# A change to a kernel

A Trainium2 kernel in Tile. Each change is traced through the code before it is run; then its result is given, and at the end why.

## The inputs

From the reference program:

~~~python
D_MODEL = 1024
BATCH = 1
SEQ = 2048
DEPTH = 1
NORM_EPS = 1e-6
HG_KDIM = 128
HG_VDIM = 128
HG_HEADS = (D_MODEL // 2) // HG_VDIM
HG_FDIM = HG_HEADS * HG_KDIM
HG_WIDTH = HG_HEADS * HG_VDIM
HG_CHUNK = 64
RW_HEAD = 64
RW_WIDTH = D_MODEL // 2
RW_HEADS = RW_WIDTH // RW_HEAD
RW_DECAY_LORA = 32
RW_AAA_LORA = 32
RW_GATE_LORA = 96
RW_SHIFT_COLS = 3 * RW_WIDTH + RW_DECAY_LORA + RW_AAA_LORA + RW_GATE_LORA
RW_GN_EPS = 64e-5
RW_SPLITS = (RW_WIDTH, 2 * RW_WIDTH, 3 * RW_WIDTH, 3 * RW_WIDTH + RW_DECAY_LORA,
             3 * RW_WIDTH + RW_DECAY_LORA + RW_AAA_LORA)
IN_SPLITS = (HG_FDIM, 2 * HG_FDIM, 2 * HG_FDIM + HG_WIDTH, 2 * HG_FDIM + 2 * HG_WIDTH,
             2 * HG_FDIM + 2 * HG_WIDTH + RW_SHIFT_COLS)
IN_COLS = 2 * HG_FDIM + 2 * HG_WIDTH + RW_SHIFT_COLS + 2 * D_MODEL
N_GROUPS = 4
EXPERTS_PER_GROUP = 8
N_EXPERTS = N_GROUPS * EXPERTS_PER_GROUP
TOP_K = 2
D_FF_EXPERT = 512
MOE_BLOCK = 128
~~~

The reference program's inputs, by name, type and shape:

~~~text
x: float32 [1, 2048, 1024]
c: float32 [1, 1024]
ada_w: float32 [1, 1024, 6144]
ada_b: float32 [1, 6144]
norm1_g: float32 [1, 1024]
w_in: float32 [1, 1024, 5792]
hg_lb: float32 [2, 512]
hg_norm_g: float32 [1, 512]
rw_mu: float32 [1, 1696]
rw_w0: float32 [1, 512]
rw_w2: float32 [1, 32, 512]
rw_a0: float32 [1, 512]
rw_a2: float32 [1, 32, 512]
rw_g2: float32 [1, 96, 512]
rw_kk: float32 [1, 512]
rw_ka: float32 [1, 512]
rw_rk: float32 [1, 8, 64]
rw_gn_w: float32 [1, 512]
rw_gn_b: float32 [1, 512]
w_proj_a: float32 [1, 512, 1024]
w_proj_b: float32 [1, 512, 1024]
w_out: float32 [1, 1024, 1024]
norm2_g: float32 [1, 1024]
router_g_w: float32 [1, 1024, 4]
router_g_b: float32 [1, 4]
router_e_w: float32 [1, 1024, 32]
router_e_b: float32 [1, 32]
exp_w_gate: float32 [1, 32, 1024, 512]
exp_w_up: float32 [1, 32, 1024, 512]
exp_w_down: float32 [1, 32, 512, 1024]
final_g: float32 [1024]
~~~

## The kernel

This version passes the check below. Parts that the changes do not touch are left out, as marked.

~~~python
import numpy as np
from contextlib import ExitStack
import concourse.bass as bass
import concourse.tile as tile
from concourse import mybir
FP = mybir.dt.float32
FR = mybir.dt.float32r
I32 = mybir.dt.int32
U8 = mybir.dt.uint8
AF = mybir.ActivationFunctionType
OP = mybir.AluOpType
AX = mybir.AxisListType
PSUM = bass.MemoryType.PSUM
DRAM = bass.MemoryType.DRAM
S_, D_ = 2048, 1024
TB = 128
WS = [[0, 7, 7], [0, 8, 8], [0, 4, 4], [0, 4, 4]]
HP = [16,16,12]
AHEAD = 5000
MS = [[0, 0, 6], [0, 0, 18]]
ADA_PE = ((0, 2), (0, 5))
EXTRA = 32
ENGINES = [mybir.EngineType.PE, mybir.EngineType.DVE, mybir.EngineType.Activation, mybir.EngineType.SP, mybir.EngineType.Pool]
ADAF = lambda s, a: s + a
GROUPS = [(0, 4), (4, 4), (8, 4), (12, 2), (14, 1), (15, 1)]
NBL = TB // 64 * 16
RQ = 128 // NBL
NI = 32 // RQ
EXPC = 0.6065306597126334
ASIDE = 65664
def bc(ap, shape):
    return ap.to_broadcast(shape)
class Ctx:
    pass
def make_consts(k):
    nc, cp = k.nc, k.cp
    with k.tc.tile_pool(name="ctmp", bufs=1) as tp:
        t_ = lambda n, dt=FP: tp.tile([128, 128], dt, name=n)
        c_ = lambda n, dt=FP, pool=cp: pool.tile([128, 128], dt, name=n)
# ... lines 40 to 65 left out
    k.mhalf = k.rc.tile([128, 8], FP, name="mhalf")
    nc.vector.memset(k.mhalf, -0.5)
    k.Msum = k.rc.tile([128, 32], FP, name="Msum")
    nc.vector.memset(k.Msum, 0.0)
def rsqrt_small(k, out, ssum, scale, eps, n, tag):
    nc = k.nc
    t = k.sm.tile([128, n], FP, name=tag)
    nc.vector.tensor_scalar(t, ssum, scale, eps, op0=OP.mult, op1=OP.add)
    nc.gpsimd.tensor_tensor(out, t, k.mhalf[:, :n], OP.pow)
def rw_consts(k, I):
    nc, cp = k.nc, k.cp
    k.rs64 = cp.tile([128, TB // 64, 64], FP, name="rs64")
    nc.gpsimd.memset(k.rs64, 1.0)
    nc.gpsimd.memset(k.rs64[:, :, 0:1], 0.0)
    k.hind = cp.tile([128, 2], FP, name="hind")
# ... lines 81 to 83 left out
    def col(name, src):
        t = cp.tile([128, 4], FP, name=name)
        nc.sync.dma_start(t, src.rearrange("(m p) -> p m", p=128))
        return t
# ... lines 88 to 91 left out
    k.kam = cp.tile([128, 4], FP, name="kam")
# ... lines 93 to 97 left out
    raws = k.wk.tile([128, 4, TB], FP, name="t1").rearrange("p m t -> p (m t)")
    for i, n in enumerate(("rw_w2", "rw_a2")):
        raw = raws[32 * i:32 * i + 32]
        nc.sync.dma_start(raw, I[n][0])
        t = cp.tile([96, 512], FR, name=n)
# ... lines 103 to 106 left out
    k.g2 = cp.tile([128, 512], FP, name="g2")
    nc.vector.memset(k.g2[0:32], 0.0)
    nc.sync.dma_start(k.g2[32:128], I['rw_g2'][0])
    k.rkw = cp.tile([128, 4, 128], FP, name="rkw")
    for m in range(4):
        nc.vector.tensor_scalar(k.rkw[:, m], k.hone, k.rkc[:, m:m + 1], None, op0=OP.mult)
    k.E0 = cp.tile([128, NI, 32], FP, name="E0")
    e = k.wk.tile([128, NI, 32], FP, name="Pl", bufs=1)
# ... lines 115 to 118 left out
    k.iv = [cp.tile([128, TB // 64, 8], FP, name=f"iv{j}") for j in range(2)]
    for t in k.iv:
        nc.vector.memset(t, 1.0)
    k.Sbd = cp.tile([128, 4, 128], FP, name="Sbd")
    nc.vector.memset(k.Sbd, 0.0)
def hp(tc, on):
    return tc.high_priority(offset=AHEAD) if on else ExitStack()
def rw_prep(k, b):
    nc = k.nc
    NC = TB // 64
    g, off = divmod(b * TB, 512)
    wk, w2p, ps = k.wk, k.wk2, k.ps
    P = wk.tile([128, 14, TB], FP, name="rwin")
    nc.sync.dma_start(P, k.RWP[g][:, :, off:off + TB].rearrange("m p t -> p m t"))
    r_, k_, v_ = P[:, 0:4], P[:, 4:8], P[:, 8:12]
    X, Y = P[:, 12], P[:, 13]
    f4 = [128, 4, TB]
    th = X[0:32]; nc.scalar.activation(th, th, AF.Tanh)
    sY = w2p.tile([128, TB], FP, name="sY", bufs=2); nc.scalar.activation(sY, Y, AF.Tanh, scale=0.5)
    nc.gpsimd.tensor_scalar(sY, sY, 0.5, 0.5, op0=OP.mult, op1=OP.add)
    nc.gpsimd.memset(sY[0:32], 0.0)
    sw = wk.tile(f4, FP, name="t1"); a = wk.tile(f4, FP, name="t2")
    S = wk.tile([96, 2, TB], FR, name="S")
# ... lines 142 to 145 left out
    for i, (bias, dst) in enumerate(((k.w0, sw), (k.a0, a))):
        pt = ps.tile(f4, FP, name="rp")
# ... lines 148 to 152 left out
    cs = wk.tile(f4, FP, name="t3")
# ... lines 154 to 156 left out
    Gm = wk.tile(f4, FP, name="Gm"); IG = wk.tile(f4, FP, name="t1")
    nc.scalar.activation(Gm, cs, AF.Exp, scale=-EXPC)
    nc.scalar.activation(IG, cs, AF.Exp, scale=EXPC)
    GE = w2p.tile([128, 4, NC], FP, name="GE", bufs=2)
    nc.gpsimd.tensor_scalar(GE.rearrange("p m c -> p (m c)"), c16(Gm)[:, :, 63], 1.0, 0.0, op0=OP.mult, op1=OP.add)
    kkr = wk.tile(f4, FP, name="t3")
    nc.gpsimd.tensor_tensor(kkr, k_, k.kkc[:, :, None].to_broadcast(f4), OP.mult)
    AR = w2p.tile([128, 4, NC, 128], FP, name="AR", bufs=2); BK = wk.tile([128, 4, NC, 128], FP, name="BK")
    c4 = lambda t: t.rearrange("p m (c t) -> p m c t", t=64)
    sq = BK.rearrange("p m c x -> p (m c x)")[:, 0:4 * TB].rearrange("p (m t) -> p m t", t=TB); nc.scalar.activation(sq, kkr, AF.Square)
    pt = ps.tile(f4, FP, name="rp")
# ... lines 168 to 185 left out
    Nd = k.dr.tile([2, NC * 8, 32, 32], FP, name="Nd")
    Gs = []
    for c in range(NC):
        Gc = w2p.tile([128, 2, 4, 128], FP, name="Gc", bufs=4)
        pts = [ps.tile([128, 4, 128], FP, name=n) for n in ("rp", "ht")]
# ... lines 191 to 193 left out
        for hp, pt in enumerate(pts):
# ... lines 195 to 200 left out
    Nl = wk.tile([128, 32, 32], FP, name="Nl")
# ... lines 202 to 205 left out
    Pl = wk.tile([128, NI, 32], FP, name="Pl")
    nc.gpsimd.tensor_scalar(Pl, k.E0, 1.0, 0.0, op0=OP.mult, op1=OP.add)
    pr = wk.tile([128, NI * 32], FP, name="pr")
# ... lines 209 to 213 left out
    Pd = k.dr.tile([2, NC * 8, 32, 32], FP, name="Pd")
# ... lines 215 to 217 left out
    Pa = w2p.tile([64, NC * 8, 32], FP, name="Pa", bufs=2)
    for hf in range(2):
        nc.sync.dma_start(Pa[hf * 32:hf * 32 + 32], Pd[hf].rearrange("x s t -> s x t"))
    BT = []
    for c in range(NC):
        pt = ps.tile([128, 512], FP, name="rp")
        for m in range(4):
            nc.tensor.transpose(pt[:, m * 128:(m + 1) * 128], BK[:, m, c, :], k.ident)
        t = w2p.tile([128, 4, 128], FP, name="BT", bufs=4)
# ... lines 227 to 229 left out
    UV = []
    for c2 in range(NC // 2):
        pt = ps.tile([128, 512], FP, name="rp")
        for m in range(4):
            nc.tensor.transpose(pt[:, m * 128:(m + 1) * 128], v_[:, m, c2 * 128:(c2 + 1) * 128], k.ident)
        for j in range(2):
            u = w2p.tile([128, 512], FP, name="UV", bufs=4)
# ... lines 237 to 240 left out
    bon = w2p.tile(f4, FP, name="bon", bufs=2)
    pt = ps.tile(f4, FP, name="rp")
# ... lines 243 to 246 left out
def rw_chain(k, b, prep):
    nc = k.nc
    NC = TB // 64
# ... lines 250 to 252 left out
    for c in range(NC):
        Gc, u = Gs[c], UV[c]
        xy = ps.tile([128, 512], FP, name="xy")
        px = ps.tile([128, 512], FP, name="px")
        R = wk.tile([64, 512], FP, name="R")
# ... lines 258 to 273 left out
        sp = ps.tile([128, 4, 128], FP, name="px")
# ... lines 275 to 282 left out
        if c % 2 == 0:
            Yb = wk.tile([128, 8, 64], FP, name="Yb")
# ... lines 285 to 287 left out
def rw_out(k, b, c2, Yb, bon, sY):
    nc, wk, ps = k.nc, k.wk, k.ps
    f = [128, 8, 64]
    sm = k.sm.tile([128, 8], FP, name="gs")
    nc.vector.tensor_reduce(sm, Yb, AX.X, OP.add)
    nc.vector.scalar_tensor_tensor(Yb, sm[:, :, None].to_broadcast(f), -1.0 / 64, Yb, op0=OP.mult, op1=OP.add)
    sq = wk.tile(f, FP, name="ysq")
    nc.scalar.activation(sq, Yb, AF.Square)
    s2 = k.sm.tile([128, 8], FP, name="gs2")
    nc.vector.tensor_reduce(s2, sq, AX.X, OP.add)
    rs = k.sm.tile([128, 8], FP, name="grs")
    rsqrt_small(k, rs, s2, 1.0 / 64, 64e-5, 8, "rst_r")
    nc.vector.tensor_tensor(sq, Yb, rs[:, :, None].to_broadcast(f), OP.mult)
    pt = ps.tile([128, 4, 128], FP, name="px")
# ... lines 302 to 304 left out
    ob = wk.tile([128, 4, 128], FP, name="Yb")
# ... lines 306 to 309 left out
    gt = ps.tile([128, 4, 128], FP, name="px")
# ... lines 311 to 316 left out
def hg_consts(k, I):
    nc, cp = k.nc, k.cp
    t = k.wk.tile([128, 4, TB], FP, name="t2")[:, 0, 0:8].rearrange("p (l h) -> p l h", l=2)
    nc.sync.dma_start(t, I['hg_lb'].rearrange("l (h p) -> p l h", p=128))
    k.hng = cp.tile([128, 4], FP, name="hng")
    nc.sync.dma_start(k.hng, I['hg_norm_g'][0].rearrange("(h p) -> p h", p=128))
    mx = cp.tile([128, 4], FP, name="lmx")
    nc.vector.tensor_tensor(mx, t[:, 0], t[:, 1], OP.max)
    e = cp.tile([128, 2, 4], FP, name="lbe")
    nc.vector.tensor_tensor(e, t, mx[:, None, :].to_broadcast([128, 2, 4]), OP.subtract)
    nc.scalar.activation(e, e, AF.Exp)
    s = cp.tile([128, 4], FP, name="lbs")
    nc.vector.tensor_tensor(s, e[:, 0], e[:, 1], OP.add)
    nc.vector.reciprocal(s, s)
    k.lb = cp.tile([128, 4], FP, name="lb")
    nc.vector.tensor_tensor(k.lb, e[:, 0], s, OP.mult)
    k.olb = cp.tile([128, 4], FP, name="olb")
    nc.vector.tensor_scalar(k.olb, k.lb, -1.0, 1.0, op0=OP.mult, op1=OP.add)
    k.nolb = cp.tile([128, 4], FP, name="nolb")
    nc.vector.tensor_scalar(k.nolb, k.olb, -0.5, None, op0=OP.mult)
    k.holb = cp.tile([128, 4], FP, name="holb")
    nc.vector.tensor_scalar(k.holb, k.olb, 0.5, None, op0=OP.mult)
    nc.vector.tensor_scalar(k.hng, k.hng, 0.5, None, op0=OP.mult)
    k.Shg = cp.tile([128, 4, 128], FP, name="Shg")
    nc.vector.memset(k.Shg, 0.0)
def hg_block(k, b):
    nc = k.nc
    NC = TB // 128
    g, off = divmod(b * TB, 512)
    wk, w2p, ps = k.hk, k.hk2, k.ps
    P = w2p.tile([128, 16, TB], FP, name="hgin", bufs=1)
# ... lines 348 to 351 left out
    def turned(name, src, ts):
        pt = ps.tile([128, 4, 128], FP, name="ht")
        for h in range(4):
            nc.tensor.transpose(pt[:, h], src[:, h, ts], k.ident)
        t = wk.tile([128, 4, 128], FP, name=name)
        nc.scalar.copy(t, pt)
        return t
    t = wk.tile(f4, FP, name="h1"); qs = wk.tile(f4, FP, name="qs")
    nc.scalar.activation(t, q_, AF.Tanh, scale=0.5)
    nc.vector.scalar_tensor_tensor(qs, t, 1.0, q_, op0=OP.add, op1=OP.mult)
    t2 = wk.tile(f4, FP, name="h2"); gs = w2p.tile(f4, FP, name="gs_")
    nc.scalar.activation(t2, g_, AF.Tanh, scale=0.5)
    nc.vector.scalar_tensor_tensor(gs, t2, 1.0, g_, op0=OP.add, op1=OP.mult)
    for h in range(4):
        nc.gpsimd.tensor_scalar(gs[:, h], gs[:, h], k.hng[:, h:h + 1], 0.0, op0=OP.mult, op1=OP.add)
    sf = wk.tile(f4, FP, name="h1")
    nc.scalar.activation(sf, f_, AF.Sigmoid)
    kf = wk.tile(f4, FP, name="kf"); ff = wk.tile(f4, FP, name="h2")
# ... lines 370 to 374 left out
    l2 = wk.tile(f4, FP, name="h1")
# ... lines 376 to 379 left out
    lf = wk.tile(f4, FP, name="lf")
    nc.vector.tensor_tensor(lf, ff, l2, OP.add)
    cum = wk.tile(f4, FP, name="cum")
# ... lines 383 to 387 left out
    for c in range(NC):
        s = w2p.tile([128, 4, 128], FP, name="scT", bufs=NC + 1)
        nc.gpsimd.memset(s, 0.0)
        sc.append(s)
    for b_ in (64, 32, 16, 8, 4, 2, 1):
        nb = 4 * TB // (2 * b_)
        vw = lambda t_: fl(t_).rearrange("p (n x) -> p n x", x=2 * b_)
        if b_ > 1:
            E = wk.tile(f4, FP, name="h1")
# ... lines 397 to 399 left out
            Xq = wk.tile(f4, FP, name="Xq")
# ... lines 401 to 403 left out
        else:
            Ep = wk.tile([128, nb, 2], FP, name="h1")
            nc.scalar.activation(Ep[:, :, 0], vw(lf)[:, :, 1], AF.Exp, scale=-0.5)
            nc.scalar.activation(Ep[:, :, 1], vw(lf)[:, :, 1], AF.Exp, scale=0.5)
            Xq = wk.tile(f4, FP, name="Xq"); Xk = wk.tile(f4, FP, name="h2")
# ... lines 409 to 411 left out
        for c in range(NC):
            pt = ps.tile([128, 4, 128], FP, name="hl", bufs=1)
# ... lines 414 to 434 left out
    E = wk.tile(f4, FP, name="h1")
    nc.scalar.activation(E, cum, AF.Exp)
    dl = k.sm.tile([128, 4, NC], FP, name="dl")
    nc.gpsimd.tensor_scalar(dl.rearrange("p h c -> p (h c)"), c8(E)[:, :, 127], 1.0, 0.0, op0=OP.mult, op1=OP.add)
    qh = wk.tile(f4, FP, name="Xq")
    nc.gpsimd.tensor_tensor(qh, E, qs, OP.mult)
    E2 = wk.tile(f4, FP, name="h2")
# ... lines 442 to 444 left out
    for c in range(NC):
        ts = slice(c * 128, c * 128 + 128)
        kT = turned("kT", kf, ts)
        op = ps.tile([128, 4, 128], FP, name="ht")
# ... lines 449 to 452 left out
        sp = ps.tile([128, 4, 128], FP, name="hl", bufs=1)
# ... lines 454 to 457 left out
        o2 = wk.tile([128, 4, 128], FP, name="o2")
        nc.scalar.activation(o2, op, AF.Square)
        s2 = k.sm.tile([128, 4], FP, name="hs2")
        nc.vector.tensor_reduce(s2, o2, AX.X, OP.add)
        rs = k.sm.tile([128, 4], FP, name="hrs")
        rsqrt_small(k, rs, s2, 1.0 / 128, 1e-6, 4, "rst_h")
        nc.vector.tensor_tensor(o2, op, rs[:, :, None].to_broadcast([128, 4, 128]), OP.mult)
        pt = ps.tile([128, 4, 128], FP, name="ht")
        for h in range(4):
            nc.tensor.transpose(pt[:, h], o2[:, h], k.ident)
        oa = wk.tile([128, 4, 128], FP, name="kT")
        nc.vector.tensor_tensor(oa, pt, gs[:, :, ts], OP.mult)
        nc.sync.dma_start(k.OAT[g][:, :, off + c * 128:off + c * 128 + 128].rearrange("m p t -> p m t"), oa)
def rowbc(ap, n):
    return bass.AP(tensor=ap.tensor, offset=ap.offset, ap=[[0, 128], [1, n]])
def silu_c(k, I):
    nc, cp = k.nc, k.cp
    cr = cp.tile([128, 8], FP, name="cr")
    nc.sync.dma_start(cr, I['c'][0].rearrange("(k p) -> p k", p=128))
    sg = cp.tile([128, 8], FP, name="csg")
    nc.scalar.activation(sg, cr, AF.Sigmoid)
    k.cs = cp.tile([128, 8], FP, name="cs")
    nc.vector.tensor_tensor(k.cs, cr, sg, OP.mult)
def ada_first(k, I):
    nc, cp = k.nc, k.cp
    col = k.ps.tile([128, 512], FP, name="rp")
    room = [k.wk2.tile([128, 2, 4, 128], FP, name="Gc", bufs=4).rearrange("p a m x -> p (a m x)") for _ in range(4)]
    room += [k.wk2.tile([128, 4, TB // 64, 128], FP, name="AR", bufs=2).rearrange("p m c x -> p (m c x)") for _ in range(2)]
    room.append(k.wk.tile([128, 4, TB // 64, 128], FP, name="BK").rearrange("p m c x -> p (m c x)"))
    room.append(k.wk.tile([128, 32, 32], FP, name="Nl").rearrange("p a b -> p (a b)"))
    big = k.hk2.tile([128, 16, TB], FP, name="hgin", bufs=1).rearrange("p m t -> p (m t)")
    room += [big[:, 0:1024], big[:, 1024:2048]]
    half = [k.wk2.tile([128, 4, 128], FP, name="BT", bufs=4).rearrange("p m x -> p (m x)") for _ in range(4)]
    half += [k.wk2.tile([128, 4, TB], FP, name="bon", bufs=2).rearrange("p m t -> p (m t)") for _ in range(2)]
    half += [k.wk2.tile([128, 512], FP, name="UV", bufs=4) for _ in range(2)]
    started = False
    for i in range(2):
        acc = [k.hk.tile([128, 4, 128], FP, name=n).rearrange("p h t -> p (h t)") for n in (("h1", "h2"), ("kf", "lf"))[i]]
# ... lines 496 to 522 left out
    ab = cp.tile([128, 16], FP, name="ab")
    nc.sync.dma_start(ab, I['ada_b'][0, 0:2048].rearrange("(j p) -> p j", p=128))
    g1 = cp.tile([128, 8], FP, name="g1c")
    nc.sync.dma_start(g1, I['norm1_g'][0].rearrange("(j p) -> p j", p=128))
    mod = cp.tile([128, 16], FP, name="mod1")
    nc.vector.tensor_tensor(mod, col[:, 0:16], ab, OP.add)
    k.B1 = mod[:, 0:8]
    k.A1 = cp.tile([128, 8], FP, name="A1")
    nc.vector.scalar_tensor_tensor(k.A1, mod[:, 8:16], 1.0, g1, op0=OP.add, op1=OP.mult)
def ada_rest(k, I, i):
    nc = k.nc
    acc = k.wk.tile([128, 512], FP, name="acc")
    for q in range(4):
        w = k.ld.tile([128, 2, 512], FP, name="xin", bufs=k.xb)
# ... lines 537 to 544 left out
    pt = k.pm.tile([128, 512], FP, name="mm", bufs=3)
    nc.tensor.matmul(pt[0:1], k.ones[:, 0:1], acc, start=True, stop=True)
    row = k.ld.tile([1, 512], FP, name="ev", bufs=3)
    nc.scalar.copy(row, pt[0:1])
    nc.sync.dma_start(k.MOD[i:i + 1], row)
def ada_bias(k, I, i, o, b):
    nc = k.nc
    nc.sync.dma_start(o, rowbc(k.MOD[2 * i], 1024))
    nc.sync.dma_start(b, rowbc(I['ada_b'][0, 2048 + i * 1024:3072 + i * 1024], 1024))
    nc.vector.tensor_tensor(o, o, b, OP.add)
def norm_x(k, I, g, i, act=False):
    nc = k.nc
    t0 = g * 512 + i * 128
    x = k.ld.tile([128, 1024], FP, name="xin", bufs=k.xb)
    nc.sync.dma_start(x, I['x'][0, t0:t0 + 128, :])
    sq = k.ld.tile([128, 512], FP, name="ev", bufs=3)
    ss = k.sm.tile([128, 2], FP, name="xss1")
    for j in range(2):
        nc.scalar.activation(sq, x[:, j * 512:(j + 1) * 512], AF.Square, accum_out=ss[:, j:j + 1])
    rs = k.sm.tile([128, 1], FP, name="xrs1")
# ... lines 565 to 569 left out
        nc.vector.tensor_scalar(x, x, rs, None, op0=OP.mult)
    return x
def turn_x(k, x, hh):
    nc = k.nc
    pt = k.pm.tile([128, 4, 128], FP, name="mm", bufs=3)
    hf = k.ld.tile([128, 4, 128], FP, name="ev", bufs=3)
# ... lines 576 to 585 left out
def hT_tiles(k):
    return tuple([k.hT.tile([128, 2, 512], FR, name=f"hT{n}{j}") for j in range(4)] for n in ("hi", "lo"))
def split_hT(k, hi, lo, src):
    k.nc.scalar.copy(hi, src)
    k.nc.vector.tensor_tensor(lo, src, hi.bitcast(FP), OP.subtract)
def first_raw(k, I):
    nc = k.nc
    P = k.wk.tile([128, 14, TB], FP, name="rwin")
    raw = [P[:, 4 * q:4 * q + 4].rearrange("p m t -> p (m t)") for q in range(3)]
    raw += [k.wk.tile([128, 4, TB], FP, name=f"t{q}").rearrange("p m t -> p (m t)") for q in range(1, 4)]
    raw += [k.wk2.tile([128, 512], FP, name="UV", bufs=4) for _ in range(2)]
    for i in range(4):
        x = norm_x(k, I, 0, i, True)
        for hh in range(2):
            pt = k.pm.tile([128, 4, 128], FP, name="mm", bufs=3)
# ... lines 601 to 606 left out
def first_hT(k, hT, raw):
    nc = k.nc
    for kk in range(8):
        hi, lo = (t[kk // 2][:, kk % 2] for t in hT)
        a, b = k.A1[:, kk:kk + 1], k.B1[:, kk:kk + 1]
        nc.gpsimd.tensor_scalar(raw[kk], raw[kk], a, b, op0=OP.mult, op1=OP.add)
        split_hT(k, hi, lo, raw[kk])
def extras(k, I, g):
    x = {}
    def norm(i):
        x[i] = norm_x(k, I, g + 1, i)
    def turn(i):
        for hh in range(2):
            k.nc.sync.dma_start(k.HT[g + 1][hh * 4:hh * 4 + 4, :, i * 128:(i + 1) * 128].rearrange("m p t -> p m t"),
                                turn_x(k, x[i], hh))
    def both(i):
        turn(i)
        norm(i + 1)
# ... lines 625 to 628 left out
def load_hT(k, srcs):
    hi, lo = hT_tiles(k)
    for j, src in enumerate(srcs):
        raw = k.ld.tile([128, 2, 512], FP, name="xin", bufs=k.xb)
        k.nc.sync.dma_start(raw, src.rearrange("m p t -> p m t"))
        split_hT(k, hi[j], lo[j], raw)
    return hi, lo
RW0, GT0 = 2048, 3744
def win_consts(k, I):
    nc, cp = k.nc, k.cp
    k.mu = cp.tile([128, 14], FP, name="mu")
    m = I['rw_mu'][0]
    nc.sync.dma_start(k.mu[:, 0:12], m[0:1536].rearrange("(j p) -> p j", p=128))
    nc.sync.dma_start(k.mu[:, 12:13], m[1536:1664].rearrange("(j p) -> p j", p=128))
    nc.sync.dma_start(k.mu[:, 13:14], m[1568:1696].rearrange("(j p) -> p j", p=128))
    k.omu = cp.tile([128, 14], FP, name="omu")
    nc.vector.tensor_scalar(k.omu, k.mu, -1.0, 1.0, op0=OP.mult, op1=OP.add)
    k.carry = cp.tile([128, 14], FP, name="carry")
    nc.vector.memset(k.carry, 0.0)
WIN = ([("rw", j, RW0 + 128 * j) for j in range(13)] + [("rw", 13, RW0 + 1568)] +
       [("hg", j, 128 * j) for j in range(16)] + [("gt", j, GT0 + 128 * j) for j in range(16)])
def parts(k, key, src):
    nc = k.nc
    w = k.ld.tile([128, 2, 4, 128], FR, name="w", bufs=4)
# ... lines 653 to 655 left out
    raw = k.ld.tile([128, 4, 128], FP, name="wraw", bufs=2)
# ... lines 657 to 659 left out
    k.split[key] = k.dr1.tile([128, 2, 4, 128], FP, name="W" + key)
    nc.sync.dma_start(k.split[key], w.bitcast(FP))
    return w
def win_tiles(k, I, hT, g, tiles):
# ... lines 664 to 666 left out
    for group, ti, c0 in tiles:
        dst = dst_of[group]
        W = [parts(k, f"{group}{ti}_{q}", I['w_in'][0, q * 512:(q + 1) * 512, c0:c0 + 128]) for q in range(2)]
        pt = k.pm.tile([128, 512], FP, name="mm", bufs=3)
# ... lines 671 to 675 left out
        ev = k.ld.tile([128, 512], FP, name="ev", bufs=3)
# ... lines 677 to 689 left out
def router_consts(k, I):
    nc = k.nc
    k.rtw = k.rc.tile([128, 8, 36], FP, name="rtw")
    nc.sync.dma_start(k.rtw[:, :, 0:4], I['router_g_w'][0].rearrange("(k p) n -> p k n", p=128))
    nc.sync.dma_start(k.rtw[:, :, 4:36], I['router_e_w'][0].rearrange("(k p) n -> p k n", p=128))
    k.rtb = k.rc.tile([128, 36], FP, name="rtb")
    nc.sync.dma_start(k.rtb[:, 0:4], rowbc(I['router_g_b'][0], 4))
    nc.sync.dma_start(k.rtb[:, 4:36], rowbc(I['router_e_b'][0], 32))
    t = k.ld.tile([128, 512], FP, name="ev", bufs=3)
# ... lines 699 to 708 left out
    pt = k.pm.tile([128, 512], FP, name="mm", bufs=3)
# ... lines 710 to 713 left out
def list_init(k):
    nc = k.nc
    init = k.ld.tile([128, 128, 4], I32, name="ev", bufs=3)
# ... lines 717 to 723 left out
    z = k.ld.tile([128, 512], FP, name="ev", bufs=3)
# ... lines 725 to 727 left out
def mixed(k, I, tiles):
    nc, ld, ps = k.nc, k.ld, k.pm
    for g, dt in tiles:
# ... lines 731 to 733 left out
        G = ld.tile([128, 2, 512], FP, name="xin", bufs=k.xb)
        nc.sync.dma_start(G, k.GTP[g].rearrange("(j d) p t -> d p j t", j=2)[dt])
        nc.scalar.activation(G, G, AF.Tanh, scale=0.5)
        for j, nm in ((1, "w_proj_b"), (0, "w_proj_a")):
            w = parts(k, f"{nm}{dt}", I[nm][0, :, dt * 128:(dt + 1) * 128])
            pt = ps.tile([128, 512], FP, name="mm", bufs=3)
# ... lines 740 to 745 left out
        ev = ld.tile([128, 512], FP, name="ev", bufs=3)
        nc.gpsimd.tensor_tensor(ev, G[:, 0], G[:, 1], OP.add)
        nc.sync.dma_start(k.MIX[g][dt], ev)
class Mid:
    def __init__(s, k, I, ctx, moe):
        s.k, s.I, s.nc, s.moe = k, I, k.nc, moe
        nc = s.nc
        s.g = ctx.enter_context(k.tc.tile_pool(name="mg", bufs=1, side="left"))
        s.gt1 = s.row(0, s.g, "gt1")
        nc.vector.tensor_scalar(s.gt1, s.gt1, 0.5, None, op0=OP.mult)
        W = []
        s.x = {}
        s.mix = {}
        s.tokens(0)
        for kk in range(8):
            raw = moe.raw()
            nc.sync.dma_start(raw, I['w_out'][0, kk * 128:(kk + 1) * 128, :])
            W.append(moe.halves(raw, nc.vector if kk % 2 else nc.gpsimd))
        s.W = W
    def row(s, i, pool, name):
        o = pool.tile([128, 1024], FP, name=name)
        b = s.moe.raw()
        ada_bias(s.k, s.I, i, o, b)
        return o
    def rows(s):
        nc = s.nc
        s.B2, s.A2 = s.row(1, s.t, "B2"), s.row(2, s.t, "A2")
        b = s.moe.raw()
        nc.sync.dma_start(b, rowbc(s.I['norm2_g'][0], 1024))
        nc.vector.scalar_tensor_tensor(s.A2, s.A2, 1.0, b, op0=OP.add, op1=OP.mult)
    def consts(s):
        k, nc = s.k, s.nc
        k.desc = s.t.tile([128, 8], FP, name="desc")
        nc.gpsimd.iota(k.desc, pattern=[[-1, 8]], base=8, channel_multiplier=0, allow_small_or_imprecise_dtypes=True)
        k.before = s.t.tile([128, 128], FP, name="before")
        nc.gpsimd.iota(k.before, pattern=[[1, 128]], base=0, channel_multiplier=-1, allow_small_or_imprecise_dtypes=True)
        nc.vector.tensor_scalar(k.before, k.before, 0.0, None, op0=OP.is_gt)
        k.ebase = s.t.tile([128, 32], FP, name="ebase")
        nc.gpsimd.iota(k.ebase, pattern=[[2048, 32]], base=0, channel_multiplier=0, allow_small_or_imprecise_dtypes=True)
    def tokens(s, i):
        nc, moe = s.nc, s.moe
        g, ts = i // 4, slice(i % 4 * 128, i % 4 * 128 + 128)
        raw = moe.raw().rearrange("p (k t) -> p k t", k=8)
        nc.sync.dma_start(raw, s.k.MIX[g][:, :, ts].rearrange("k p t -> p k t"))
        s.mix[i] = moe.halves(raw.rearrange("p k t -> p (k t)"), nc.vector)
        x = moe.raw()
        nc.sync.dma_start(x, s.I['x'][0, i * 128:(i + 1) * 128, :])
        s.x[i] = x
    def tile(s, i):
        k, nc = s.k, s.nc
        hi, lo = (t.rearrange("p (k t) -> p k t", k=8) for t in s.mix.pop(i))
        x = s.x.pop(i)
        for h in range(2):
            sl = slice(h * 512, h * 512 + 512)
            pt = s.moe.pg.tile([128, 512], FP, name=("G", "U", "Y0", "Y1")[i % 2 * 2 + h], bufs=1)
            for kk in range(8):
                wh, wl = s.W[kk]
                nc.tensor.matmul(pt, hi[:, kk], wh[:, sl], start=(kk == 0), stop=False)
                nc.tensor.matmul(pt, hi[:, kk], wl[:, sl], start=False, stop=False)
                nc.tensor.matmul(pt, lo[:, kk], wh[:, sl], start=False, stop=(kk == 7))
            t = s.g.tile([128, 512], FP, name="wot", bufs=2)
            nc.vector.tensor_tensor(t, pt, s.gt1[:, sl], OP.mult)
            (nc.vector if i == 15 else nc.gpsimd).tensor_tensor(x[:, sl], x[:, sl], t, OP.add)
        return x
    def after(s, i, x, lg):
# ... lines 811 to 813 left out
        xT = s.t.tile([128, 8, 128], FP, name="h2T", bufs=2)
        for q in range(2):
            pt = ps.tile([128, 4, 128], FP, name="tr", bufs=4)
# ... lines 817 to 819 left out
        h = s.t.tile([128, 1024], FP, name="h2", bufs=2)
        ss = k.sm.tile([128, 1], FP, name="xss")
        nc.scalar.activation(h, x, AF.Square, accum_out=ss)
        rs = k.sm.tile([128, 1], FP, name="xrs")
        rsqrt_small(k, rs, ss, 1.0 / 1024, 1e-6, 1, "rst_m")
        pt = ps.tile([128, 512], FP, name="tr", bufs=4)
# ... lines 826 to 828 left out
        nc.vector.scalar_tensor_tensor(h, x, rs, s.A2, op0=OP.mult, op1=OP.mult)
        nc.vector.tensor_tensor(h, h, s.B2, OP.add)
        nc.sync.dma_start(k.H2[t0:t0 + 128, :], h)
    def early(s, n):
        s.xs = {}
        for i in range(n):
            s.tokens(i + 1)
            s.xs[i] = s.tile(i)
    def run(s, ctx):
        s.moe.lasting()
        s.k.md = s.t = ctx.enter_context(s.k.tc.tile_pool(name="md", bufs=1, side="right"))
        s.rows()
        s.consts()
        xs, n, due = s.xs, len(s.xs), []
        for i in range(n, 17):
            if i < 15:
                s.tokens(i + 1)
            if i < 16:
                xs[i] = s.tile(i)
            if i == 15:
                s.moe.first()
            for j in [j for j in sorted(xs) if j < i]:
                i0, c = [(i0, c) for i0, c in GROUPS if i0 <= j < i0 + c][0]
                if j == i0:
                    lg = s.t.tile([128, 4, 36], FP, name="lg", bufs=4)
# ... lines 854 to 860 left out
def first_of_max(k, v, mx, n, name):
    nc = k.nc
    c = v.shape[1]
    sh = [128, c, n]
    eq = k.md.tile([128, 4, n], FP, name=name + "q", bufs=4)[:, :c]
    nc.vector.tensor_tensor(eq, v, mx[:, :, None].to_broadcast(sh), OP.is_equal)
    nc.vector.tensor_tensor(eq, eq, k.desc[:, 0:n][:, None, :].to_broadcast(sh), OP.mult)
    m = k.md.tile([128, 4], FP, name=name + "m", bufs=4)[:, :c]
    nc.vector.tensor_reduce(m, eq, AX.X, OP.max)
    nc.vector.tensor_tensor(eq, eq, m[:, :, None].to_broadcast(sh), OP.is_equal)
    return eq
def route(k, i0, c, lg, ps):
    nc, md = k.nc, k.md
    T = lambda n, *sh: md.tile([128, 4, *sh], FP, name=n, bufs=4)[:, :c]
# ... lines 875 to 895 left out
    pq = T("pq", 8); nc.vector.scalar_tensor_tensor(pq, o1, -2.0, pe, op0=OP.mult, op1=OP.add)
    p2 = T("p2"); nc.vector.tensor_reduce(p2, pq, AX.X, OP.max)
    o2 = first_of_max(k, pq, p2, 8, "o2")
    sm = T("smw"); nc.vector.tensor_tensor(sm, p1, p2, OP.add)
    nc.vector.reciprocal(sm, sm)
    nc.vector.tensor_tensor(sm, sm, pg, OP.mult)
    W = []
    for j, p in enumerate((p1, p2)):
        W.append(T(f"wt{j}"))
        nc.vector.tensor_tensor(W[j], p, sm, OP.mult)
    zero = T("zero"); nc.vector.tensor_scalar(zero, W[1], 0.0, None, op0=OP.is_equal)
    E = []
    for j, o in enumerate((o1, o2)):
        e = T(f"E{j}", 4, 8)
        nc.vector.tensor_tensor(e, og[:, :, :, None].to_broadcast(s4), o[:, :, None, :].to_broadcast(s4), OP.mult)
        E.append(e.rearrange("p i g e -> p i (g e)"))
    some = T("some"); nc.vector.tensor_scalar(some, zero, -1.0, 1.0, op0=OP.mult, op1=OP.add)
# ... lines 913 to 916 left out
    M = T("M", 32); nc.vector.tensor_tensor(M, E[0], E[1], OP.add)
    pt = ps.tile([128, 512], FP, name="tr", bufs=4)
# ... lines 919 to 925 left out
    for j, e in enumerate(E):
        t = T("pt" + str(j), 32); nc.vector.tensor_tensor(t, pos, e, OP.mult)
        d = T("d" + str(j)); nc.vector.tensor_reduce(d, t, AX.X, OP.add)
        if j == 1:
            nc.vector.tensor_tensor(d, d, aside, OP.add)
        di = md.tile([128, 4], I32, name="di" + str(j), bufs=4)[:, :c]
        nc.vector.tensor_copy(di, d)
        row = md.tile([128, 4, 4], FP, name="lrow" + str(j), bufs=4)[:, :c]
# ... lines 934 to 945 left out
class Moe:
    RING, RAW, LATE = 12, 7, 8
    def __init__(s, k, I, ctx):
        s.k, s.I, s.nc, s.tc, s.stack = k, I, k.nc, k.tc, ctx
        tp = k.tc.tile_pool
        s.w = ctx.enter_context(tp(name="mw", bufs=1, side="left"))
        s.pg = ctx.enter_context(tp(name="mpg", bufs=1, space=PSUM, side="left"))
        s.pieces, s.raws = {}, {}
        s.todo = [(e, i) for e in range(k.NE) for i in range(12)] + [(k.NE, i) for i in range(16)]
        s.done = s.loaded = s.slot = 0
        s.summed, s.late = False, []
        s.t = None
    def lasting(s):
        tp = s.tc.tile_pool
        s.ps = s.stack.enter_context(tp(name="mpt", bufs=1, space=PSUM, side="right"))
        s.mr = s.stack.enter_context(tp(name="mr", bufs=1, side="right"))
        s.gt2 = s.mr.tile([128, 1024], FP, name="gt2")
        ada_bias(s.k, s.I, 3, s.gt2, s.raw())
        s.cnt = s.mr.tile([1, 32], I32, name="cnt")
        s.most = s.mr.tile([1, 1], I32, name="most")
    def raw(s):
        n, s.slot = s.slot, s.slot + 1
        if s.t and n % (s.RAW + s.LATE) >= s.RAW:
            return s.t.tile([128, 1024], FP, name="raw2", bufs=s.LATE)
        return s.w.tile([128, 1024], FP, name="raw", bufs=s.RAW)
    def first(s):
        for _ in range(min(s.RAW, len(s.todo))):
            s.load_next()
        s.pump(s.RING)
    def load_next(s, queue=None):
        if s.loaded < len(s.todo) and (s.summed or s.loaded < s.k.NE * 12):
            s.load(queue or s.nc.sync, *s.todo[s.loaded])
            s.loaded += 1
    def pump(s, n):
        for _ in range(n):
            if s.done < len(s.todo):
                s.split(*s.todo[s.done])
                s.done += 1
                s.load_next()
    def upto(s, e, i):
        s.pump(max(0, min(e * 12 + i, len(s.todo)) - s.done))
    def consts(s):
        k = s.k
        s.t = s.stack.enter_context(k.tc.tile_pool(name="mt", bufs=1, side="right"))
        s.slot = s.RAW
    def counts(s):
        pt = s.ps.tile([128, 512], FP, name="tr", bufs=4)
        s.nc.tensor.matmul(pt[:, 0:32], s.k.ones, s.k.Msum, start=True, stop=True)
        s.nc.vector.tensor_copy(s.cnt, pt[0:1, 0:32])
        s.nc.vector.tensor_reduce(s.most, pt[0:1, 30:32], AX.X, OP.max)
    def load(s, queue, e, i):
        I = s.I
        if e == s.k.NE and i >= s.RAW + s.LATE:
            raw = s.t.tile([128, 8, 128], FR, name="il" if i % 2 else "ih", bufs=1).rearrange("p k t -> p (k t)").bitcast(FP)
        else:
            raw = s.raw()
        if e == s.k.NE:
            queue.dma_start(raw, s.k.X2[i * 128:(i + 1) * 128, :])
        elif i < 8:
            src = I['exp_w_gate' if i % 2 == 0 else 'exp_w_up'][0, e, (i // 2) * 256:(i // 2 + 1) * 256, :]
            queue.dma_start(raw, src.rearrange("(p k) n -> p (k n)", k=2))
        else:
            queue.dma_start(raw, I['exp_w_down'][0, e, (i - 8) * 128:(i - 7) * 128, :])
        s.raws[e, i] = raw
    def norm(s, xs, rs=None):
        rs = s.roots(xs) if rs is None else rs
        for j, x in enumerate(xs):
            s.nc.vector.scalar_tensor_tensor(x, x, rs[:, j:j + 1], s.fg, op0=OP.mult, op1=OP.mult)
    def roots(s, xs):
        k, nc, n = s.k, s.nc, len(xs)
        ss = k.sm.tile([128, 4], FP, name="fss")[:, :n]
        for j, x in enumerate(xs):
            nc.scalar.activation(s.junk, x, AF.Square, accum_out=ss[:, j:j + 1])
        rs = k.sm.tile([128, 4], FP, name="frs")[:, :n]
        rsqrt_small(k, rs, ss, 1.0 / 1024, 1e-6, n, "rst_h")
        return rs
    def sums(s, lst):
        x = s.raw()
        s.nc.gpsimd.indirect_dma_start(out=x, out_offset=None, in_=s.k.X2,
                                       in_offset=bass.IndirectOffsetOnAxis(ap=lst.bitcast(I32)[:, 0:1], axis=0),
                                       bounds_check=S_ - 1, oob_is_err=False)
        return x
    def place(s, lst, x):
        s.nc.gpsimd.indirect_dma_start(out=s.O[0], out_offset=bass.IndirectOffsetOnAxis(ap=lst.bitcast(I32)[:, 0:1], axis=0),
                                       in_=x, in_offset=None, bounds_check=S_ - 1, oob_is_err=False)
    def last_rows(s):
        k, nc, NE = s.k, s.nc, s.k.NE
        xs = [s.raws.pop((NE, j)) for j in range(12, 16)]
        rs = s.roots(xs)
        ls = [s.lists[:, e, 0] for e in (NE - 2, NE - 1)]
        gs = [s.sums(l) for l in ls]
        y = s.own()
        s.norm(xs, rs)
        for j, x in enumerate(xs):
            nc.sync.dma_start(s.O[0, (12 + j) * 128:(13 + j) * 128, :], x)
        nc.vector.tensor_tensor(gs[1], gs[1], y, OP.add)
        s.norm(gs)
        for l, x in zip(ls, gs):
            s.place(l, x)
    def again(s, lst):
        x = s.sums(lst)
        s.norm([x])
        s.place(lst, x)
    def split(s, e, i):
        nc = s.nc
        if e == s.k.NE:
            if i % 4 == 3:
                xs = [s.raws.pop((e, j)) for j in range(i - 3, i + 1)]
                s.norm(xs)
                for j, x in enumerate(xs):
                    nc.sync.dma_start(s.O[0, (i - 3 + j) * 128:(i - 2 + j) * 128, :], x)
            return
        s.pieces[e, i] = s.halves(s.raws.pop((e, i)), nc.vector)
    def halves(s, raw, eng):
        hi = s.w.tile([128, 1024], FR, name="whi", bufs=s.RING)
        lo = s.w.tile([128, 1024], FR, name="wlo", bufs=s.RING)
        s.nc.scalar.copy(hi, raw)
        eng.tensor_tensor(lo, raw, hi.bitcast(FP), OP.subtract)
        return hi, lo
    def gather(s, lst, x):
        s.nc.gpsimd.indirect_dma_start(out=x, out_offset=None, in_=s.k.H2,
                                       in_offset=bass.IndirectOffsetOnAxis(ap=lst.bitcast(I32)[:, 0:1], axis=0),
                                       bounds_check=S_ - 1, oob_is_err=False)
    def banks(s, names, inner):
        return [s.ps.tile([128, 512], FP, name="tr", bufs=4) if inner else s.pg.tile([128, 512], FP, name=n) for n in names]
    def x_turn(s, x, q):
        pt = s.ps.tile([128, 4, 128], FP, name="tr", bufs=4)
        for j in range(4):
            c, odd = divmod(q * 4 + j, 2)
            s.nc.tensor.transpose(pt[:, j], x[:, c * 256 + odd:(c + 1) * 256:2], s.k.ident)
        return pt
    def x_split(s, pt, hi, lo, q):
        v = slice(q * 4, q * 4 + 4)
        s.nc.scalar.copy(hi[:, v], pt)
        s.nc.vector.tensor_tensor(lo[:, v], pt, hi[:, v].bitcast(FP), OP.subtract)
    def x_tiles(s, tag="x"):
        return tuple(s.t.tile([128, 8, 128], FR, name=tag + n, bufs=1) for n in "hl")
    def block(s, e, lst, xh, xl, inner=False, mid=None, turn=None):
        nc, k = s.nc, s.k
        mm = lambda *a, **kw: nc.tensor.matmul(*a, skip_group_check=True, **kw)
        end = e == k.NE - 1 and not inner
        pump = (lambda n: None) if inner or end else s.pump
        G, U = s.banks(("G", "U"), inner)
        hv = [slice(0, 256), slice(256, 512)]
        def prod(P, j, kk):
            h, l = (t[:, (kk % 2) * 512:(kk % 2) * 512 + 512] for t in s.pieces[e, (kk // 2) * 2 + j])
            mm(P, xh[:, kk], h, start=kk == 0, stop=False)
            mm(P, xh[:, kk], l, start=False, stop=False)
            mm(P, xl[:, kk], h, start=False, stop=kk == 7)
        for k2 in range(4):
            for j, P in enumerate((G, U)):
                prod(P, j, 2 * k2)
                prod(P, j, 2 * k2 + 1)
                if 0 < k2 < 3:
                    pump(1)
            if end and k2 in (1, 2):
                s.pump(4)
            if k2 == 0 and mid:
                mid()
                if e == k.NE - 1:
                    s.junk = s.gx[2]
                    while s.loaded < len(s.todo):
                        s.load_next()
                pump(2)
        hid = [s.t.tile([128, 256], FP, name=f"hid{q}", bufs=1) for q in range(2)]
# ... lines 1111 to 1115 left out
        for q in range(2):
            if turn:
                px.append(s.x_turn(turn[0], q))
            pt = s.ps.tile([128, 2, 128], FP, name="tr", bufs=4)
            for j in range(2):
                nc.tensor.transpose(pt[:, j], hid[q][:, j * 128:(j + 1) * 128], k.ident)
            hh.append(s.t.tile([128, 2, 128], FR, name=f"hh{q}", bufs=1))
            hl.append(s.t.tile([128, 2, 128], FR, name=f"hl{q}", bufs=1))
            nc.scalar.copy(hh[q], pt)
            nc.vector.tensor_tensor(hl[q], pt, hh[q].bitcast(FP), OP.subtract)
        for q, p in enumerate(px):
            s.x_split(p, turn[1], turn[2], q)
        pump(2)
        if end:
            s.pump(4)
            s.late.pop()()
        Y = s.banks(("Y0", "Y1"), inner)
        for kk in range(4):
            wh, wl = s.pieces[e, 8 + kk]
            for i, (st, mv) in enumerate(((hh, wh), (hh, wl), (hl, wh))):
                for h in range(2):
                    mm(Y[h], st[kk // 2][:, kk % 2], mv[:, h * 512:(h + 1) * 512], start=kk + i == 0, stop=kk + i == 5)
            if kk < 3:
                pump(1)
        late = e == k.NE - 2 and not inner
        y = s.gx[(e + 1) % 2] if late else s.t.tile([128, 1024], FP, name="y", bufs=2)
        def own():
            for h in range(2):
                sl = slice(h * 512, h * 512 + 512)
                nc.vector.scalar_tensor_tensor(y[:, sl], Y[h], lst[:, 2:3], s.gt2[:, sl], op0=OP.mult, op1=OP.mult)
            return y
        if end:
            s.own = own
            return
        own()
        def add(n=128):
            nc.gpsimd.indirect_dma_start(
                out=k.X2, out_offset=bass.IndirectOffsetOnAxis(ap=lst.bitcast(I32)[0:n, 1:2], axis=0), in_=y[0:n], in_offset=None,
                compute_op=OP.add)
        if late:
            s.late.append(add)
        elif inner:
            add()
        else:
            n = nc.values_load(s.cnt[0:1, e:e + 1], engines=[mybir.EngineType.Pool], min_val=0, max_val=2048)
            with s.tc.If(n > 96) as many:
                add()
            with many.Else():
                with s.tc.If(n > 80) as some:
                    add(96)
                with some.Else():
                    add(80)
        if not inner:
            s.upto(e + 1, 12)
    def run(s, O):
        k, nc, tc = s.k, s.nc, s.tc
        s.stack.enter_context(tc.manual_schedule())
        NE = k.NE
        s.consts()
        s.O = O
        lists = s.lists = s.t.tile([128, NE, 4, 4], FP, name="lists")
        rows = k.LIST[0:65536, :].rearrange("(e a p) c -> p e a c", e=32, p=128)
        for e in range(min(NE, 3)):
            nc.sync.dma_start(lists[:, e], rows[:, e, 0:4])
        more = {}
        s.gx = [s.t.tile([128, 1024], FP, name=f"gx{j}") for j in range(3)]
        for j in range(3):
            (nc.vector if j else nc.gpsimd).memset(s.gx[j], 0.0)
        def second(e):
            more[e] = x = s.gx[2]
            n = nc.values_load(s.cnt[0:1, e:e + 1], engines=[mybir.EngineType.Pool], min_val=0, max_val=2048)
            with tc.If(n > 128):
                s.gather(lists[:, e, 1], x)
        def first(e):
            x = s.gx[e % 2]
            s.gather(lists[:, e, 0], x)
            return x
        s.counts()
        xs = [first(0)]
# ... lines 1195 to 1197 left out
        for q in range(2):
            s.x_split(s.x_turn(xs[0], q), *hl, q)
        for _ in range(s.LATE):
            s.load_next(nc.scalar)
        second(0)
        for e in range(NE):
            n = nc.values_load(s.cnt[0:1, e:e + 1], min_val=0, max_val=2048)
            x = more.pop(e)
            def past():
                def step(lst, nxt):
                    hl = s.x_tiles("i")
                    pts = [s.x_turn(x, q) for q in range(2)]
                    s.gather(nxt, x)
                    for q in range(2):
                        s.x_split(pts[q], *hl, q)
                    s.block(e, lst, *hl, inner=True)
                l = lists[:, e]
                with tc.If(n > 128, label=f"past{e}"):
                    step(l[:, 1], l[:, 2])
                    with tc.If(n > 256):
                        step(l[:, 2], l[:, 3])
                        with tc.If(n > 384):
                            cur = s.t.tile([128, 4], FP, name="gcl", bufs=1)
                            nc.gpsimd.tensor_copy(cur, l[:, 3])
                            with tc.For_i(0, (n + 127) // 128 - 3, 1) as j:
                                old = s.t.tile([128, 4], FP, name="gco", bufs=1)
                                nc.gpsimd.tensor_copy(old, cur)
                                nc.sync.dma_start(cur, k.LIST[bass.ds(j * 128 + (e * 2048 + 512), 128), :])
                                step(old, cur)
                if e + 2 < NE:
                    xs.append(first(e + 2))
                if e + 1 < NE:
                    second(e + 1)
                if e == 0 and NE > 3:
                    for a in range(4):
                        nc.sync.dma_start(lists[:, 3:, a], rows[:, 3:NE, a])
            if e == max(NE - 2, 0):
                s.fg = s.gx[e % 2]
                nc.sync.dma_start(s.fg, rowbc(s.I['final_g'], 1024))
            turn = None
            if e + 1 < NE:
                nxt = s.x_tiles()
                turn = (xs[e + 1], *nxt)
            if e == NE - 1:
                most = nc.values_load(s.most, min_val=0, max_val=2048)
            tc.mark_branch_hint_location(f"past{e}", "LikelyTaken", engines=ENGINES)
            s.block(e, lists[:, e, 0], *hl, mid=past, turn=turn)
            hl = nxt
            if e >= NE - 3:
                s.summed = True
                while s.loaded < min(s.done + s.RAW + s.LATE, len(s.todo)):
                    s.load_next()
        s.last_rows()
        with tc.If(most > 128):
            for e in (NE - 2, NE - 1):
                n = nc.values_load(s.cnt[0:1, e:e + 1], min_val=0, max_val=2048)
                with tc.If(n > 128):
                    s.again(lists[:, e, 1])
                    with tc.If(n > 256):
                        cur = s.t.tile([128, 4], FP, name="gcl", bufs=1)
# ... lines 1258 to 1260 left out
def build(ctx, tc, I, out, NE=32):
    k = Ctx()
    k.nc, k.tc, k.flip, k.NE = tc.nc, tc, 0, NE
    nc = tc.nc
    tp = tc.tile_pool
# ... lines 1266 to 1268 left out
    k.RWP = [dr1.tile([14, 128, 512], FP, name=f"RWP{g}") for g in range(4)]
    k.HGP = [dr1.tile([16, 128, 512], FP, name=f"HGP{g}") for g in range(4)]
    k.GTP = [dr1.tile([16, 128, 512], FP, name=f"GTP{g}") for g in range(4)]
    k.OAT = [dr1.tile([4, 128, 512], FP, name=f"OAT{g}") for g in range(4)]
    k.OBT = [dr1.tile([4, 128, 512], FP, name=f"OBT{g}") for g in range(4)]
    k.X2 = dr1.tile([2176, 1024], FP, name="X2")
    k.H2 = dr1.tile([2048, 1024], FP, name="H2")
    k.LIST = dr1.tile([ASIDE + 2048, 4], FP, name="LIST")
    k.MIX = [dr1.tile([8, 128, 512], FP, name=f"MIX{g}") for g in range(4)]
    k.HT = [dr1.tile([8, 128, 512], FP, name=f"HT{g}") for g in range(4)]
    k.MOD = dr1.tile([8, 512], FP, name="MOD")
# ... lines 1280 to 1283 left out
    with ExitStack() as c2:
        c1, c3, c4 = ExitStack(), ExitStack(), ExitStack()
        R = lambda n, **kw: c3.enter_context(tp(name=n, bufs=1, side="right", **kw))
        L = lambda n, **kw: c1.enter_context(tp(name=n, bufs=1, side="left", **kw))
# ... lines 1288 to 1299 left out
        for g in range(5):
            todo = list(WIN) if g < 4 else []
            mix = [(q, d) for q in range(4) for d in range(8)] if g == 4 else []
            if 0 < g < 4:
                hT = load_hT(k, [k.HT[g][m:m + 2] for m in (0, 2, 4, 6)])
            def fill(n):
                if g < 4:
                    for _ in range(min(n, len(todo))):
                        win_tiles(k, I, hT, g, [todo.pop(0)])
                        if extra and len(todo) < EXTRA:
                            extra.pop(0)()
                else:
                    mixed(k, I, [mix.pop(0) for _ in range(n)])
# ... lines 1313 to 1345 left out
_INS = ['x', 'c', 'ada_w', 'ada_b', 'norm1_g', 'w_in', 'hg_lb', 'hg_norm_g', 'rw_mu', 'rw_w0', 'rw_w2', 'rw_a0',
        'rw_a2', 'rw_g2', 'rw_kk', 'rw_ka', 'rw_rk', 'rw_gn_w', 'rw_gn_b', 'w_proj_a', 'w_proj_b', 'w_out', 'norm2_g',
        'router_g_w', 'router_g_b', 'router_e_w', 'router_e_b', 'exp_w_gate', 'exp_w_up', 'exp_w_down', 'final_g']
def kernel(**inputs):
# ... lines 1350 to 1353 left out
    for name in _INS:
        a = np.ascontiguousarray(inputs[name])
        arrays[f"in_{name}_dram"] = a
        aps[name] = nc.dram_tensor(f"in_{name}_dram", a.shape, mybir.dt.from_np(a.dtype), kind="ExternalInput").ap()
    out = nc.dram_tensor("out_0_dram", (1, S_, D_), FP, kind="ExternalOutput").ap()
# ... lines 1359 to 1364 left out
~~~

## The check

Each version is built for the chip and then run in the instruction-level simulator with its race detector on. The run must end, and the outputs must be finite and agree with the reference within bounds. A version can fail by a data race, a semaphore race, a deadlock, NaN or inf, wrong values, a read of memory that it has not written, or a refusal by the build. The simulator fills memory that was never written with NaN and refuses most reads of bytes that still belong to an earlier tile. Tile gives a tile its slot at its first write; tiles of one tag take their slots in the order in which the code first writes them, while other ready work may be reordered; a deadlock over slots is found when the kernel is built.

## Change 1, to the kernel above

~~~diff
--- before.py
+++ after.py
@@ -992,7 +992,7 @@
         pt = s.ps.tile([128, 512], FP, name="tr", bufs=4)
         s.nc.tensor.matmul(pt[:, 0:32], s.k.ones, s.k.Msum, start=True, stop=True)
         s.nc.vector.tensor_copy(s.cnt, pt[0:1, 0:32])
-        s.nc.vector.tensor_reduce(s.most, pt[0:1, 30:32], AX.X, OP.max)
+        s.nc.vector.tensor_reduce(s.most, pt[0:1, 29:32], AX.X, OP.max)
     def load(s, queue, e, i):
         I = s.I
         if e == s.k.NE and i >= s.RAW + s.LATE:
@@ -1029,19 +1029,12 @@
         s.nc.gpsimd.indirect_dma_start(out=s.O[0], out_offset=bass.IndirectOffsetOnAxis(ap=lst.bitcast(I32)[:, 0:1], axis=0),
                                        in_=x, in_offset=None, bounds_check=S_ - 1, oob_is_err=False)
     def last_rows(s):
-        k, nc, NE = s.k, s.nc, s.k.NE
-        xs = [s.raws.pop((NE, j)) for j in range(12, 16)]
-        rs = s.roots(xs)
-        ls = [s.lists[:, e, 0] for e in (NE - 2, NE - 1)]
-        gs = [s.sums(l) for l in ls]
-        y = s.own()
-        s.norm(xs, rs)
-        for j, x in enumerate(xs):
-            nc.sync.dma_start(s.O[0, (12 + j) * 128:(13 + j) * 128, :], x)
-        nc.vector.tensor_tensor(gs[1], gs[1], y, OP.add)
-        s.norm(gs)
-        for l, x in zip(ls, gs):
-            s.place(l, x)
+        x, y = s.parts[2], s.own()
+        for l, p in zip(s.last, s.parts[:2]):
+            s.place(l, p)
+        s.nc.vector.tensor_tensor(x, x, y, OP.add)
+        s.norm([x])
+        s.place(s.last[2], x)
     def again(s, lst):
         x = s.sums(lst)
         s.norm([x])
@@ -1098,14 +1091,21 @@
                 prod(P, j, 2 * k2 + 1)
                 if 0 < k2 < 3:
                     pump(1)
-            if end and k2 in (1, 2):
+            if end and k2 == 1:
                 s.pump(4)
+            if end and k2 == 2:
+                s.last = [s.lists[:, i, 0] for i in range(k.NE - 3, k.NE)]
+                s.parts = [s.sums(l) for l in s.last]
             if k2 == 0 and mid:
                 mid()
                 if e == k.NE - 1:
                     s.junk = s.gx[2]
                     while s.loaded < len(s.todo):
                         s.load_next()
+                if end:
+                    s.pump(4)
+                    for a in s.late:
+                        a()
                 pump(2)
         hid = [s.t.tile([128, 256], FP, name=f"hid{q}", bufs=1) for q in range(2)]
         for q in range(2):
@@ -1127,8 +1127,8 @@
             s.x_split(p, turn[1], turn[2], q)
         pump(2)
         if end:
-            s.pump(4)
-            s.late.pop()()
+            s.pump(8)
+            s.norm(s.parts[:2])
         Y = s.banks(("Y0", "Y1"), inner)
         for kk in range(4):
             wh, wl = s.pieces[e, 8 + kk]
@@ -1137,8 +1137,8 @@
                     mm(Y[h], st[kk // 2][:, kk % 2], mv[:, h * 512:(h + 1) * 512], start=kk + i == 0, stop=kk + i == 5)
             if kk < 3:
                 pump(1)
-        late = e == k.NE - 2 and not inner
-        y = s.gx[(e + 1) % 2] if late else s.t.tile([128, 1024], FP, name="y", bufs=2)
+        late = k.NE - 3 <= e < k.NE - 1 and not inner
+        y = s.gx[(e + 1) % 2] if e == k.NE - 2 and not inner else s.t.tile([128, 1024], FP, name="y", bufs=2)
         def own():
             for h in range(2):
                 sl = slice(h * 512, h * 512 + 512)
@@ -1243,13 +1243,13 @@
             tc.mark_branch_hint_location(f"past{e}", "LikelyTaken", engines=ENGINES)
             s.block(e, lists[:, e, 0], *hl, mid=past, turn=turn)
             hl = nxt
-            if e >= NE - 3:
+            if e >= NE - 4:
                 s.summed = True
                 while s.loaded < min(s.done + s.RAW + s.LATE, len(s.todo)):
                     s.load_next()
         s.last_rows()
         with tc.If(most > 128):
-            for e in (NE - 2, NE - 1):
+            for e in (NE - 3, NE - 2, NE - 1):
                 n = nc.values_load(s.cnt[0:1, e:e + 1], min_val=0, max_val=2048)
                 with tc.If(n > 128):
                     s.again(lists[:, e, 1])
~~~

### Trace

1. The diff, in order.
   - `counts`: the reduce into `s.most` reads `pt[0:1, 29:32]`, not `30:32`.
   - `last_rows`: no longer handles X2 tiles 12 to 15 or does any gathering; it places `s.parts[0]` and `s.parts[1]`, adds `y` to `s.parts[2]`, norms and places it.
   - `block`, k2 loop: for the last expert, `pump(4)` and every late add after `mid()`; `pump(4)` at k2=1; three `s.sums` into the raw tags at k2=2.
   - `block`, after the hidden transposes: `pump(8)` and `s.norm(s.parts[:2])`, replacing `pump(4)` and `s.late.pop()()`.
   - `late` covers NE-3 and NE-2; NE-3's y uses tag "y" (bufs=2), NE-2's stays in `gx[1]`.
   - `run`: `summed` from NE-4; the overflow loop gains NE-3.

2. `s.most`: with NE=32, columns 29, 30, 31 are experts NE-3, NE-2, NE-1. `pt[:, 0:32]` is fully written by the matmul, and the read is three fp32 in one partition of one bank. It matches the widened loop. Legal.

3. Are the 16 X2 tiles all normed and stored? `s.upto(e + 1, 12)` in block 30 brings `done` to 31*12+12=384=NE*12. In block 31, `pump` is the empty lambda, so only `s.pump` counts: 4 at k2=0 (i=0..3), 4 at k2=1 (4..7), 8 later (8..15). The split acts at i=3, 7, 11, 15. Total 16, so removing 12..15 from `last_rows` loses nothing.

4. Names read by the first norm, now at k2=0: `s.junk = s.gx[2]` is set just above, in the same `if k2 == 0 and mid`, before the new `pump(4)`. `s.fg = gx[0]` was loaded before block 30. Does anything overwrite `gx[0]`? xs[30] was turned in block 29, NE-2's y goes to `gx[31%2]=gx[1]`, and `first(e + 2)` stops at e=29 with `gx[1]`. `fg` survives.

5. Loads after the earlier `summed`. `loaded` runs 15 ahead of `done`. After block 28, done=30*12=360 and loaded=375, so the while loop adds nothing. Block 29 pumps 12, so loaded reaches 387: X2 tiles 0..2 are loaded in that block. Block 30 takes tiles 3..14, and block 31 loads tile 15 into tag "il". Tiles 0..14 take 15 raw() slots (7+8), all in turn.
   The rows 0..2 can miss NE-3's contribution. The main list is covered by `parts[0]`; overflow rows, by `again` through the widened loop. Rows of experts up to 28 are in X2 in program order before these loads.

6. Slots for the three sums. The raw counter is then 15 past tile 0, so sums 0, 1, 2 draw the tags of tiles 0, 1, 2. Those tiles are popped, normed and stored by the pump at k2=0, before k2=2. Their stores wait on nothing later. No slot cycle; `again` later draws tags of tiles already stored.

7. Tag "y". NE-3's y now lives from the end of block 29 to block 31 after `mid()`. In between, the inner blocks of past(30) and past(31) write y tiles, up to one per step plus one in the loop. Could they need the held slot? Slots come from a free pool, and each inner y is released after its own immediate `add()`, so one free slot serves each in turn; NE-2's y is not in this tag. NE-1's own y is first written in `last_rows`, after the late adds. Two slots suffice.

8. NE-2's y in `gx[1]`: xs[31] was turned in block 30 before `own()` writes it, and the late add reads it in block 31 with no writer in between. Each `add` closure holds its own `lst` and `y`, so the loop `for a in s.late` adds both correctly.

9. `add()` with 128 rows for NE-3, where the If chain chose 80, 96 or 128. The destination index is column 1; X2 has 2176 rows, 128 beyond the tokens. How the padding of the list is initialised sits partly in left-out lines. The late add of NE-2 used the same 128-row form with the same columns, and every list shares one initialisation written by `list_init`, so the index range is common to both experts.

10. DMA order. Consecutive accumulates into X2 must not overlap, since the Trainium skill's DMA page says an accumulate loses a write landing between its read and its write, and that only the completion semaphore orders them. The two late adds, the tile loads and the three gathers all name the Tile DRAM tile `k.X2`, so Tile inserts waits for WAW, WAR and RAW. Ordered, including across the If blocks of past.

11. Values for tokens with two experts.
    - 29 and 30: both sums follow both late adds; either placed row is complete.
    - 29 and 31, both in main lists: `parts[0]` lacks 31's y, but `s.place(s.last[2], x)` comes last and writes sum plus y. The same holds for 30 and 31.
    - 31 overflow with 29 or 30: the inner add ran in `mid()`, before the sums, so it is included.
    O is written by the bulk stores (pump up to i=15), then place 0, 1, 2, overlapping writes to one tensor in program order.

12. Overflow of 29 with a main-list slot in 31: `again(lists[:, 29, 1])` would read X2, where 31's y is never added, and overwrite the good row. Does that happen? It needs count[29] > 128 and such a token. The If chain at 80 and 96 suggests main counts often below 128, and the same hole already existed between 30 and 31. The counts are not printed; the draw is unseen. It stays a data-dependent doubt and no certain fault.

13. Rows skipped by `bounds_check` in the sums: the slots held normed X2 tiles, so those bytes are finite, are normed in their own partitions, and `place` skips the same indices. The `norm` of `parts[:2]` after pump(8) reuses "fss", "frs", "rst_h" in sequence with no rs held across another norm, less live than before.

14. Weighing: no certain fault was found. The riskiest new access is the gather into `s.parts` after the late adds, closed by the dependence on `k.X2` and by the tiles stored in the pump at k2=0. The remaining risks are the overflow overlap in step 12 (wrong values) and the long-held y slot in step 7 (deadlock). The forecast is that it passes.

Verdict before the run: it passes the check (chance of passing: 83 in 100).

### Result

The version deadlocked.

~~~text
DeadlockException: Deadlock detected!
Tile y_40712 (needed by I-40596, BassTileConditionalBlock from kernel.py::1215) is waiting for a slot of tag 'y' (without tag= or offset=, a tile's tag is its name) of pool 'mt' (bufs=2); only 1 of that tag's slots is held (by y_40551), but this control-flow block can't start until as many are free as its body uses.
If the tiles on a line above must be live at the same time, raise bufs= for their tag or give some of them another tag.
  line 1359, in kernel: with tile.TileContext(nc, schedule_with_timeline_sim=True) as tc:
~~~

## Trying a fix

The message says that the conditional block at line 1215, the `If(n > 128)` of `past`, needs both slots of tag `y` (bufs=2) free, while y_40551 holds one. The widened `late` makes NE-3's `y` such a holder: `own()` writes it at the end of block 29, and its add is issued in block 31 after `mid()`. `past(30)` comes between, and its steps allocate `y`. The block cannot start, and the release lies behind it. Step 7's one-slot reuse does not apply.

NE-3's `y` needs a place outside that tag. More bufs would cost 4 KiB per partition and might only raise what the body uses. `gx[0]` is free once block 29 has turned `xs[30]`, provided `s.fg` moves; tag `ih` is free after `past(31)`.

~~~diff
--- before.py
+++ after.py
@@ -1101,4 +1101,6 @@
                 if e == k.NE - 1:
                     s.junk = s.gx[2]
+                    s.fg = s.t.tile([128, 8, 128], FR, name="ih", bufs=1).rearrange("p k t -> p (k t)").bitcast(FP)
+                    nc.sync.dma_start(s.fg, rowbc(s.I['final_g'], 1024))
                     while s.loaded < len(s.todo):
                         s.load_next()
@@ -1139,5 +1141,5 @@
                 pump(1)
         late = k.NE - 3 <= e < k.NE - 1 and not inner
-        y = s.gx[(e + 1) % 2] if e == k.NE - 2 and not inner else s.t.tile([128, 1024], FP, name="y", bufs=2)
+        y = s.gx[(e + 1) % 2] if late else s.t.tile([128, 1024], FP, name="y", bufs=2)
         def own():
             for h in range(2):
@@ -1232,7 +1234,4 @@
                     for a in range(4):
                         nc.sync.dma_start(lists[:, 3:, a], rows[:, 3:NE, a])
-            if e == max(NE - 2, 0):
-                s.fg = s.gx[e % 2]
-                nc.sync.dma_start(s.fg, rowbc(s.I['final_g'], 1024))
             turn = None
             if e + 1 < NE:
~~~

No late `y` now occupies tag `y`, so both slots are free before `past(30)` and `past(31)`. `gx[0]` and `gx[1]` carry the late values with no writer until their adds. `s.fg` enters `ih` after the last inner block and before the first norm, in the form that tile 15 already uses with `il`; no space is added. Remaining risks are a fault hidden behind the deadlock and the overflow overlap of step 12, which depends on the data. A pass is likely. Chance of passing: 83 in 100.

The patched version passed the check.

The run confirms that the deadlock is gone and that the outputs agree for this draw; the patched version was not run on a chip. The patch cures the fault: the late add stays, outside tag `y`. It gives up loading `s.fg` before block 30. The three hunks were tested only together. Step 12's doubt stays: `again` for expert 29 or 30 reads an X2 that lacks expert 31's own y.

## Why change 1 failed

The rule comes from the message: a control-flow block "can't start until as many are free as its body uses". Tile schedules an `If` as a discrete unit, so its slots are counted at its start. In the kernel before the change, expert 29's `y` was consumed by its own If chain before the next block, and the one late `y`, expert 30's, lay in `gx`, outside the tag.

On a chip. The build stops while the instructions are being ordered, so no program exists and nothing reaches a chip.

The trace in hindsight. Step 7 went wrong: "each inner y is released after its own immediate `add()`, so one free slot serves each in turn". It assumed that tiles inside an `If` body claim slots one by one as ordinary code does. Step 7 had counted the inner tiles, one per `step` call, and had placed the late add after `mid()`. Setting that count against the slots of tag `y` that are free where `with tc.If(n > 128, label=f"past{e}")` starts in block 30 would have exposed the fault.

Step 7's "Two slots suffice" therefore falls. Step 14 kept the slot as a remaining risk but forecast a pass. Step 5's "The rows 0..2 can miss NE-3's contribution" was too narrow: all 16 X2 tiles are loaded before the late adds of block 31. All of them therefore lack the main-list y of experts 29 and 30, and `parts` covers those rows whichever tile they are in. Step 5 was also wrong to count expert 29's overflow rows as missing: their inner adds run in `past(29)`, before the first X2 tile is loaded, so the tiles already hold them.

Step 4 was right about the failing version; in the patched version `gx[0]` holds expert 29's y, and `s.fg` lies in `ih`.

The doubt in step 12, overflow of 29 overlapping a main row of 31, concerns lines that the patch does not change; the patched version passed the check, and other counts were not run.

To carry over. When a change lengthens a tile's life across a control-flow block of Tile, such as an `If`, whose body does not use that tile and first writes all the tiles of that tag that it does use, count the slots of that tag which the whole body uses and check that as many are free at the block's start; where they are not, the held tile's last reader must not be ordered after the block, or the tile needs a place outside the tag, or the body must use fewer tiles of that tag, or the tag needs at least as many slots as the body and the held tile use together.
